# A change to a kernel

A Trainium2 kernel in raw Bass. Each change is traced through the code before it is run; then its result is given, and at the end why.

## The inputs

From the reference program:

~~~python
D_MODEL = 2048
BATCH = 1
SEQ = 256
DEPTH = 2
N_MIXERS = 2
N_GLA_LAYERS = (DEPTH + 1) // 2
N_FOX_LAYERS = DEPTH // 2
GLA_HEADS = 4
GLA_KEY_DIM = D_MODEL // 2
GLA_VAL_DIM = D_MODEL
GLA_HEAD_K = GLA_KEY_DIM // GLA_HEADS
GLA_HEAD_V = GLA_VAL_DIM // GLA_HEADS
GLA_GATE_RANK = 16
GLA_GATE_TEMP = 16.0
GLA_CHUNK = 64
GLA_IN = 2 * GLA_KEY_DIM + 2 * GLA_VAL_DIM + GLA_GATE_RANK
FOX_HEAD_DIM = 128
FOX_HEADS = D_MODEL // FOX_HEAD_DIM
FOX_BLOCK = 128
FOX_IN = 4 * D_MODEL + FOX_HEADS
D_FF = ((8 * D_MODEL + 2) // 3 + 255) // 256 * 256
RMS_EPS = 1e-6
kernel_name = "hybrid_gla_fox_interleaved"
_drawn_inputs = setup_inputs
def setup_inputs(seed: int = 0) -> dict:
    key = jax.random.key(seed)
    ks = jax.random.split(key, 17)
    f32 = jnp.float32
    def nrm(k, shape, scale):
        return jax.random.normal(k, shape, f32) * scale
    D = D_MODEL
    return {
        "x": nrm(ks[0], (BATCH, SEQ, D), 1.0),
        "norm_mix": 1.0 + nrm(ks[1], (DEPTH, D), 0.02),
        "norm_ffn": 1.0 + nrm(ks[2], (DEPTH, D), 0.02),
        "gla_w_in": nrm(ks[3], (N_GLA_LAYERS, D, GLA_IN), D ** -0.5),
        "gla_w_g2": nrm(ks[4], (N_GLA_LAYERS, GLA_GATE_RANK, GLA_KEY_DIM), GLA_GATE_RANK ** -0.5),
        "gla_b_g2": nrm(ks[5], (N_GLA_LAYERS, GLA_KEY_DIM), 0.02),
        "gla_o_gain": 1.0 + nrm(ks[6], (N_GLA_LAYERS, GLA_HEAD_V), 0.02),
        "gla_w_o": nrm(ks[7], (N_GLA_LAYERS, GLA_VAL_DIM, D), GLA_VAL_DIM ** -0.5),
        "fox_w_in": nrm(ks[8], (N_FOX_LAYERS, D, FOX_IN), D ** -0.5),
        "fox_b_f": 1.0 + nrm(ks[9], (N_FOX_LAYERS, FOX_HEADS), 0.1),
        "fox_q_gain": 1.0 + nrm(ks[10], (N_FOX_LAYERS, FOX_HEAD_DIM), 0.02),
        "fox_k_gain": 1.0 + nrm(ks[11], (N_FOX_LAYERS, FOX_HEAD_DIM), 0.02),
        "fox_w_o": nrm(ks[12], (N_FOX_LAYERS, D, D), D ** -0.5),
        "ffn_w_gate": nrm(ks[13], (DEPTH, D, D_FF), D ** -0.5),
        "ffn_w_up": nrm(ks[14], (DEPTH, D, D_FF), D ** -0.5),
        "ffn_w_down": nrm(ks[15], (DEPTH, D_FF, D), D_FF ** -0.5),
    }
def setup_inputs(seed=0):
    import zlib
    import numpy as np
    out = dict(_drawn_inputs(seed))
    spreads = {}
    factors = {'norm_ffn': 3.019,
     'gla_b_g2': 8.0,
     'gla_o_gain': 4.389,
     'fox_b_f': 36.2,
     'fox_q_gain': 32.992,
     'fox_k_gain': 34.592}
    for name, (base, spread) in spreads.items():
        noise = np.random.default_rng([zlib.crc32(name.encode()), seed]).standard_normal(out[name].shape)
        drawn = base * np.exp(spread * noise) if base else spread * noise
        out[name] = __import__('jax').numpy.asarray(drawn.astype(out[name].dtype))
    for name, factor in factors.items():
        out[name] = (out[name] * factor).astype(out[name].dtype)
    return out
~~~

## The kernel

This version passes the check below. Parts that the changes do not touch are left out, as marked.

~~~python
from contextlib import ExitStack
import numpy as np
import concourse.bass as bass
from concourse import mybir
F32 = mybir.dt.float32
F32R = mybir.dt.float32r
U32 = mybir.dt.uint32
ALU = mybir.AluOpType
ACT = mybir.ActivationFunctionType
AX = mybir.AxisListType
P = 128
Q = 32
SLOTS = 4
KC_CHUNK = 2
N = 512
TB = 2
# ... lines 17 to 19 left out
class Lin:
    def __init__(self, base, per=0, reg=None):
        self.base, self.per, self.reg = base, per, reg
    def __add__(self, k):
        return Lin(self.base + k, self.per, self.reg)
    def __mul__(self, k):
        return Lin(self.base * k, self.per * k, self.reg)
    def rounds(self):
        assert self.per % SLOTS == 0
        return Lin(self.base // SLOTS, self.per // SLOTS, self.reg)
    @property
    def v(self):
        return self.base if self.reg is None else self.reg * self.per + self.base
def wait(eng, sem, count):
    if count.reg is not None or count.base > 0:
        eng.wait_ge(sem, count.v)
def build(nc, x, norm_mix, norm_ffn, gla_w_in, gla_w_g2, gla_b_g2, gla_o_gain, gla_w_o,
          fox_w_in, fox_b_f, fox_q_gain, fox_k_gain, fox_w_o, w_gate, w_up, w_down, out):
    S, D = x.shape[1], x.shape[2]
    KC = D // P
    DT = D // N
    CH = KC // KC_CHUNK
# ... lines 42 to 49 left out
    GH = D // HV
# ... lines 51 to 63 left out
    G = {}
# ... lines 65 to 68 left out
        g += tiles
    SEVEN = 4
    ORDER = [("one", 0, j) for j in range(SEVEN, SEVEN + 6)]
    for j in range(SEVEN):
        ORDER += [("seven", 0, j), ("seven", 1, j)]
        if j + 1 < SEVEN:
            ORDER += [("one", 0, SEVEN + 6 + 4 * j + m) for m in range(4)]
    ORDER += [("one", 0, j) for j in range(SEVEN + 6 + 4 * (SEVEN - 1), HCH)]
    ORDER += [("one", 1, j) for j in range(SEVEN, HCH)]
# ... lines 78 to 92 stand in the diff
    def gate_chunk(c_up, i):
        return Lin(c_up + 2 * CH * i) if isinstance(i, int) else Lin(c_up, 2 * CH, i)
    LAST0 = max(n for n, (kind, t, j) in enumerate(ORDER) if t == 0 or kind == "seven")
    DONE = LAST0 + 5
    C_GV = C["gla_in"] + 2 * QT * CH
    C_FV = C["fox_in"] + 2 * DT * CH
    ctx = ExitStack()
    with ctx:
        def sb(name, shape, dt=F32):
            return ctx.enter_context(nc.sbuf_tensor(name, shape, dt))
        def sem(name):
            return ctx.enter_context(nc.semaphore(name))
# ... lines 105 to 111 left out
        xt_hi = sb("xt_hi", [P, KC, S], F32R)
        xt_lo = sb("xt_lo", [P, KC, S], F32R)
        raw = sb("raw", [P, SLOTS, KC_CHUNK * N])
        w_hi = sb("w_hi", [P, SLOTS, KC_CHUNK * N], F32R)
        w_lo = sb("w_lo", [P, SLOTS, KC_CHUNK * N], F32R)
# ... lines 117 to 140 left out
        base = -(-nc.sbuf_base // 512) * 512
        room = [0]
        def at(name, shape, offset, dt=F32):
            size = 4 * int(np.prod(shape[1:]))
            room[0] = max(room[0], offset + size)
            return nc.alloc_sbuf_tensor_at(name, shape, dt, offset=base + offset)
        K = 1024
        ht_hi = at("ht_hi", [P, HC, S], 0, F32R)
        ht_lo = at("ht_lo", [P, HC, S], 44 * K, F32R)
        hraw = at("ht_raw", [P, N // P, S], 88 * K)
# ... lines 151 to 174 left out
        ac = at("gla_ac", [P, GH, P], 86 * K)
# ... lines 176 to 182 left out
        fwn_hl = at("fox_wn_hl", [P, NCOLS], 68 * K, F32R)
        fz = at("fox_z", [FH, 5, S], 72 * K)
        psums = at("fox_sums", [P, 2, FH], 91 * K)
        prec = at("fox_rec", [P, 2, FH], 91 * K + 128)
        pmax = at("fox_max", [P, 2, 2], 91 * K + 256)
        assert base + room[0] <= nc.sbuf_usable_end, (base, room[0], nc.sbuf_usable_end)
        def over(name, shape, address, dt=F32):
            return nc.alloc_sbuf_tensor_at(name, shape, dt, offset=address)
        s_raw = [over(f"sum_raw{i}", [P, 2, 4, P], a) for i, a in enumerate(s_at)]
        s_lo = [over(f"sum_lo{i}", [P, 2, 4, P], a, F32R) for i, a in enumerate(s_at)]
        xt_half = 4 * KC * S // 2
        ht_sq = act[:, :, :].rearrange("p b n -> p (b n)").rearrange("p (j f) -> p j f", j=4)
        HQ = hraw[:, :, :].rearrange("p i (e c) -> p e i c", c=Q)
# ... lines 196 to 203 stand in the diff
        u_sum = over("product_sums", [P, 4, N], xt_at + 3 * xt_half)
        c_dram = nc.dram_tensor("minus_c", [FH, S], F32, kind="Internal").ap()
        acc = ctx.enter_context(nc.psum_tensor("acc", [P, 2, TB, N], F32))
        tp = ctx.enter_context(nc.psum_tensor("tp", [P, 4, S], F32))
        wk = ctx.enter_context(nc.psum_tensor("wk", [P, 2, N], F32))
        wk4 = wk[:, :, :].rearrange("p b (f t) -> p (b f) t", t=S)
        landed = [sem(f"chunk_landed_{s}") for s in range(SLOTS)]
        hi_done, lo_done, chunk_used = sem("hi_done"), sem("lo_done"), sem("chunk_used")
        x_landed = [sem(f"x_landed_{h}") for h in range(CH)]
# ... lines 213 to 248 left out
        diff_raw, diff_hi, diff_lo, diff_used = (sem("differences_made"), sem("differences_high"),
                                                 sem("differences_low"), sem("seven_products"))
        x_sum_raw, x_sum_hi, x_sum_lo = sem("x_sums_made"), sem("x_sums_high"), sem("x_sums_low")
        diff_part = sem("first_differences_made")
        moved = sem("squares_moved")
        p1_gate, gate_sums, gate_joined, up_joined = (sem("first_gate_product_read"), sem("gate_sums_made"),
                                                      sem("gate_joined"), sem("up_joined"))
        p1_read, u_made, x_joined = sem("first_product_read"), sem("product_sums_made"), sem("x_joined")
        seven_acc = [tp[:, 2 * i:2 * i + 2, :].rearrange("p a t -> p (a t)") for i in range(2)]             + [wk[:, i, :] for i in range(2)]
# ... lines 258 to 261 left out
        def _(sp):
# ... lines 263 to 274 left out
            def swiglu(layer, c_up, c_down):
                g_up = G[f"ffn{layer}"]
                def move(t):
# ... lines 278 to 281 left out
                    if t == 0:
                        sp.wait_ge(x_sum_raw, layer + 1)
                    elif t <= SEVEN // 2:
                        sp.wait_ge(sum_raw, layer * (SEVEN // 2) + t)
# ... lines 286 to 321 left out
        def _(pe):
            def turn(n, second=ident):
                wait(pe, tp_hi, n)
                wait(pe, tp_lo, n)
                wait(pe, staged, n + 1)
                for kk in range(N // P):
                    for b in range(TB):
                        last = pe.transpose(tp[:, kk, b * P:(b + 1) * P], stage[:, b, kk * P:(kk + 1) * P],
                                            (second if b else ident)[:, :])
                last.then_inc(turned, 1)
            def tile(pair, c, off, hi, lo, chunks=CH, turn_n=None, mid=None, before=None, ready=None,
                     rows_first=False, second=ident):
                for j in range(chunks):
                    if before is not None:
                        before(j)
                    if ready is not None and j == chunks - 2:
                        pe.wait_ge(tp_hi, ready)
                        pe.wait_ge(tp_lo, ready)
                    if j == 4:
                        if turn_n is not None:
                            turn(turn_n, second)
                        if mid is not None:
                            mid()
                    if j == 6 and turn_n is not None:
                        wait(pe, tp_hi, turn_n + 1)
                        wait(pe, tp_lo, turn_n + 1)
                    slot = (c.base + off + j) % SLOTS
                    wait(pe, lo_done, c + (off + j + 1))
                    order = [(r, b) for r in range(KC_CHUNK) for b in range(TB)]
                    if rows_first and j == chunks - 1:
                        order = [(r, b) for b in range(TB) for r in range(KC_CHUNK)]
                    for r, b in order:
                        k = j * KC_CHUNK + r
                        wh = w_hi[:, slot, r * N:(r + 1) * N]
                        wl = w_lo[:, slot, r * N:(r + 1) * N]
                        o = acc[:, pair, b, :]
                        xh, xl = hi[:, k, b * P:(b + 1) * P], lo[:, k, b * P:(b + 1) * P]
                        pe.matmul(o, xh, wh, start=(k == 0), stop=False)
                        pe.matmul(o, xh, wl, start=False, stop=False)
                        last = pe.matmul(o, xl, wh, start=False, stop=(k == chunks * KC_CHUNK - 1))
                        if rows_first and j == chunks - 1 and (r, b) == (KC_CHUNK - 1, 0):
                            last.then_inc(rows_summed, 1)
                    last.then_inc(chunk_used, 1)
            def three(o, xh, xl, wh, wl, start, stop):
                pe.matmul(o, xh, wh, start=start, stop=False)
                pe.matmul(o, xh, wl, start=False, stop=False)
                return pe.matmul(o, xl, wh, start=False, stop=stop)
            def seven_products(c, n, j, step, first, last, ends, layer):
# ... lines 370 to 372 left out
                block0, block1 = slice(0, P), slice(P, S)
                upper, lower = slice(0, N), slice(N, 2 * N)
                pe.wait_ge(lo_done, c + n + 2)
                if first:
                    pe.wait_ge(sum_lo, SEVEN // 2 * (layer + 1))
                three(seven_acc[0], ht_hi[:, k, block0], ht_lo[:, k, block0], w_hi[:, a, upper], w_lo[:, a, upper],
                      first, last)
                three(acc[:, 0, 0, :], ht_hi[:, k + 1, block0], ht_lo[:, k + 1, block0], w_hi[:, a, lower],
                      w_lo[:, a, lower], False, ends).then_inc(chunk_used, 1)
                three(acc[:, 1, 0, :], s_hi[i][:, jj, 3, :], s_lo[i][:, jj, 3, :], w_hi[:, b, lower],
                      w_lo[:, b, lower], first, False).then_inc(chunk_used, 1)
                pe.wait_ge(diff_lo, step + 1)
                three(seven_acc[1], s_hi[i][:, jj, 0, :], s_lo[i][:, jj, 0, :], d_hi[:, 0, :], d_lo[:, 0, :],
                      first, last)
                three(seven_acc[3], s_hi[i][:, jj, 2, :], s_lo[i][:, jj, 2, :], d_hi[:, 1, :], d_lo[:, 1, :],
                      first, last)
                three(seven_acc[2], s_hi[i][:, jj, 1, :], s_lo[i][:, jj, 1, :], d_hi[:, 2, :], d_lo[:, 2, :],
                      first, last)
                three(acc[:, 0, 1, :], ht_hi[:, k + 1, block1], ht_lo[:, k + 1, block1], d_hi[:, 3, :],
                      d_lo[:, 3, :], False, ends).then_inc(diff_used, 1)
            def gate_up(layer, c_up, i):
                c = gate_chunk(c_up, i)
                step = gate_step(layer, i)
                block0, block1 = slice(0, P), slice(P, S)
                upper, lower = slice(0, N), slice(N, 2 * N)
# ... lines 398 to 428 stand in the diff
                    c0 = c + pp * 2 * HCH
                    for n, (kind, t, j) in enumerate(ORDER):
                        if kind == "seven":
                            if t == 0:
                                seven_products(c0, n, j, down_step(layer, pp, j), j == 0,
                                               j == SEVEN - 1, n + 1 == LAST0, layer)
                            continue
                        if pp == 0 and t == 0 and j == HCH - 2:
# ... lines 437 to 445 left out
                        for r, b in order:
                            k = KC_CHUNK * j + r
                            rows, cols = slice(b * P, (b + 1) * P), slice(r * N, (r + 1) * N)
                            begins = r == 0 and (n == 0 or (t == 1 and b == 1 and j == SEVEN))
# ... lines 450 to 453 left out
                        last.then_inc(chunk_used, 1)
# ... lines 455 to 469 left out
            def out_and_ffn(c_o, g_o, c_up, g_up, c_down, g_down, second):
# ... lines 471 to 475 left out
                with pe.Fori(1, GU0) as i:
                    cc = Lin(c_up, 2 * CH, i)
# ... lines 478 to 486 left out
                pe.wait_ge(tp_hi, g_up + FT - 1)
                pe.wait_ge(tp_lo, g_up + FT - 1)
# ... lines 489 to 640 left out
            jobs[slots[first + 9]] = lambda: (pe.wait_ge(pT_done, FH), turn(Lin(fy)), pv(1))
# ... lines 642 to 649 left out
        def _(ac):
            chain = [0]
            def link(ins):
                ins.then_inc(act_chain, 1)
                chain[0] += 1
                ac.wait_ge(act_chain, chain[0])
            def hi(c, j):
# ... lines 657 to 659 left out
                wait(ac, chunk_used, cj + (1 - SLOTS))
                nc.scalar.activation(w_hi[:, slot, :], raw[:, slot, :], ACT.Copy).then_inc(hi_done, 1)
            def tile(c, off, empty, turned_tile=None, mid=None, chunks=CH, after_8=None, swapped_tile=None):
                for j in range(3):
                    hi(c, off + j)
                if empty is not None:
                    empty()
                for j in range(3, 7):
                    hi(c, off + j)
                if turned_tile is not None:
                    turned_tile()
                if mid is not None:
                    mid()
                hi(c, off + 7)
                if swapped_tile is not None:
                    swapped_tile()
                if chunks > CH:
                    if after_8 is not None:
                        after_8()
                    long_tail(c, off)
# ... lines 680 to 685 left out
            def sums_hi(i):
                ac.wait_ge(sum_raw, i + 1)
                nc.scalar.activation(s_hi[i % (SEVEN // 2)][:, :, :, :], s_raw[i % (SEVEN // 2)][:, :, :, :],
                                     ACT.Copy).then_inc(sum_hi, 1)
            def read_p1(g):
                ac.wait_ge(diff_used, down_step(g // (DT // 2), g % (DT // 2), SEVEN - 1) + 1)
                nc.scalar.activation(u_sum[:, 0, :], seven_acc[0], ACT.Copy).then_inc(p1_read, 1)
            def diff_high(step):
                ac.wait_ge(diff_raw, step + 1)
                nc.scalar.activation(d_hi[:, :, :], d_raw[:, :, :], ACT.Copy).then_inc(diff_hi, 1)
            def down(c, layer, events):
                for pp in range(DT // 2):
                    c0 = c + pp * 2 * HCH
                    for n, (kind, t, j) in enumerate(ORDER):
                        if (kind, t) == ("seven", 1):
                            slot = (c0 + n) % SLOTS
                            ac.wait_ge(landed[slot], (c0 + n) // SLOTS * 16 + 16)
                            ac.wait_ge(chunk_used, c0 + n + 1 - SLOTS)
                            nc.scalar.activation(w_hi[:, slot, N:2 * N], raw[:, slot, N:2 * N],
                                                 ACT.Copy).then_inc(hi_done, 1)
                            diff_high(down_step(layer, pp, j))
                        else:
                            hi(Lin(c0), n)
                        if (pp, n) in events:
                            events[pp, n]()
            def gate_up(layer, c_up, i, silu, turn):
                c = gate_chunk(c_up, i)
                for n, (kind, t, j) in enumerate(ORDER_GU):
                    if (kind, t) == ("seven", 1):
                        slot = (c.base + n) % SLOTS
                        wait(ac, landed[slot], (c + n).rounds() * 16 + 16)
# ... lines 717 to 735 stand in the diff
                    ac.wait_ge(staged, n + 1)
                elif t:
                    ac.wait_ge(squared, t)
                for b in range(TB):
                    last = nc.scalar.activation(act[:, b, :], src[:, b, :], ACT.Square,
                                                accum_out=sumsq[:, norm, b, t:t + 1])
                last.then_inc(squared, 1)
            def turn_x(n, gain, t, src=tp):
                ac.wait_ge(turned, n + 1)
                for kk in range(4):
                    k = 4 * t + kk
                    last = nc.scalar.activation(xt_hi[:, k, :], src[:, kk, :], ACT.Copy,
                                                scale=gcol[:, gain + k:gain + k + 1])
                last.then_inc(tp_hi, 1)
            def turn_h(layer, n, t):
                wait(ac, moved, (t + (layer * FT + 1)) * 256)
                dst = ht_hi[:, bass.ds(t.v * 4, 4), :] if t.reg is not None else ht_hi[:, 4 * t.base:4 * t.base + 4, :]
                nc.scalar.activation(dst.rearrange("p k (b i c) -> p (k b) i c", b=TB, c=Q), HQ,
                                     ACT.Copy).then_inc(tp_hi, 1)
            def turn_y(n, t, gain):
                ac.wait_ge(turned, n + 1)
                if gain is None:
                    nc.scalar.activation(yt_hi[:, 4 * t:4 * t + 4, :], tp[:, :, :], ACT.Copy).then_inc(tp_hi, 1)
# ... lines 759 to 763 left out
            def scaled(dst, pair, used, scale, func, done, free=None):
                wait(ac, chunk_used, used)
# ... lines 766 to 771 left out
            def narrow_split(src, hl, which):
                ac.wait_ge(narrow_landed[which], 16)
                nc.scalar.activation(hl[:, :], src[:, :], ACT.Copy).then_inc(narrow_hi, 1)
            def narrow_read(which):
                ac.wait_ge(narrow_mm, which + 1)
                nc.scalar.activation(narrow[:, :], wk[0:R, 0, 0:S], ACT.Copy)
                nc.scalar.activation(narrow_low[:, :], wk[Q:Q + R, 0, 0:S], ACT.Copy).then_inc(narrow_out, 1)
            def out_and_ffn(c_o, g_o, c_up, g_up, c_down, g_down, norm, first, first_turn, after):
# ... lines 780 to 785 left out
                def silu(i):
                    count = i if isinstance(i, int) else 0
                    reg = i is not None and not isinstance(i, int)
                    wait(ac, chunk_used, Lin(c_up + CH, 2 * CH, i) if reg else Lin(c_up + (2 * count + 1) * CH))
                    wait(ac, staged, Lin(g_up, 1, i) if reg else Lin(g_up + count))
                    if i is None:
                        ac.wait_ge(rstd_ready, norm + 1)
                    wait(ac, moved, gate_tile(layer, i or 0) * 256)
                    for b in range(TB):
                        last = nc.scalar.activation(act[:, b, :], acc[:, 0, b, :], ACT.Silu,
                                                    scale=rstd[:, norm, b:b + 1])
                    last.then_inc(gate_done, 1)
                tile(Lin(c_up), 0, lambda: squares(g_o + 3, norm, 3), lambda: turn_x(g_o + 3, gain, 3))
                layer = int(g_down is None)
                tile(Lin(c_up), CH, lambda: silu(None), lambda: x_sums_hi(layer))
                for i in range(1, 1 + SEVEN // 2):
                    cc = Lin(c_up + i * 2 * CH)
                    tile(cc, 0, None)
# ... lines 804 to 821 stand in the diff
                    events[pp, DONE] = lambda pp=pp: read_p1(layer * (DT // 2) + pp)
                if not layer:
                    gain = GAIN_MIX1
                    for t, pp, n in ((0, 0, DONE + 6), (1, 1, 4), (2, 1, DONE + 6)):
                        events[pp, n] = lambda t=t: squares(g_down + t, after, t)
                        events[pp, n + 6] = lambda t=t: turn_x(g_down + t, GAIN_MIX1, t, hraw)
                down(c_down, layer, events)
            def load_narrow(dst, src, which):
                ac.wait_ge(pad_made, 1 + which)
                ac.dma_start(dst[:, 0:KC * NW].rearrange("p (k r) -> p k r", r=NW)[:, :, 0:R],
                             src.rearrange("(k p) r -> p k r", p=P)).then_inc(narrow_landed[which], 16)
# ... lines 833 to 868 left out
            def gla_rstd():
# ... lines 870 to 872 left out
                nc.scalar.activation(grstd[:, 1:2], wk[:, 1, 1:2], ACT.Copy).then_inc(grstd_ready, 1)
# ... lines 874 to 877 left out
            def stage_qk(t):
                ac.wait_ge(chunk_used, C["gla_in"] + (t + 1) * CH)
# ... lines 880 to 885 left out
            def gate_weights():
                ac.wait_ge(small_landed, 64)
                nc.scalar.activation(w_g2s[:, :], w_g2[:, :], ACT.Copy).then_inc(g2_hi, 1)
# ... lines 889 to 958 left out
            def raw_squares(t):
                wait(ac, chunk_used, Lin(cf + (t.base + 1) * CH, t.per * CH, t.reg))
# ... lines 961 to 977 left out
            def scale_k(t):
# ... lines 979 to 983 left out
                nc.scalar.activation(s, s, ACT.Copy, scale=gqk[:, 0:1]).then_inc(k_scaled, 1)
# ... lines 985 to 988 left out
            ac.wait_ge(chunk_used, C["fox_in"])
# ... lines 990 to 1014 left out
            def prob_read(h0):
                for h in (h0, h0 + 1):
                    ac.wait_ge(prob_turned, h + 1)
                    src = tp[:, 2 * (h % 2):2 * (h % 2) + 2, :].rearrange("p a t -> p (a t)")
                    nc.scalar.activation(pT[:, h, :], src[:, 0:3 * P], ACT.Copy).then_inc(pT_done, 1)
# ... lines 1020 to 1044 left out
        def _(ve):
            chain = [0]
            def link(ins):
                ins.then_inc(dve_chain, 1)
                chain[0] += 1
                ve.wait_ge(dve_chain, chain[0])
            def lo(c, j):
                slot = (c.base + j) % SLOTS
                wait(ve, hi_done, c + (j + 1))
                nc.vector.tensor_tensor(w_lo[:, slot, :], raw[:, slot, :], w_hi[:, slot, :].bitcast(F32),
                                        ALU.subtract).then_inc(lo_done, 1)
            def tile(c, off, empty=None, turned_tile=None, mid=None, chunks=CH, late=None, swaps=None, after_8=None,
                     swapped_tile=None):
                for j in range(8):
                    lo(c, off + j)
                    if j == 2 and empty is not None:
                        empty()
                    if j == 3 and late is not None:
                        late()
                    if j == 6 and turned_tile is not None:
                        turned_tile()
                    if j == 6 and mid is not None:
                        mid()
                    if swaps is not None:
                        swaps(j)
                if swapped_tile is not None:
                    swapped_tile()
                if chunks > CH:
                    if after_8 is not None:
                        after_8()
                    with ve.Fori(0, 3) as i:
                        for j in range(SLOTS):
                            lo(Lin(c.base + off + 8, SLOTS, i), j)
                    for j in range(20, HCH):
                        lo(c, off + j)
            def add_x(n, m, pair, used, t, saved):
                ve.wait_ge(chunk_used, used)
# ... lines 1082 to 1086 left out
                nc.vector.tensor_tensor(stage[:, :, :], acc[:, pair, :, :], xres[:, :, t * N:(t + 1) * N],
                                        ALU.add).then_inc(staged, 1)
# ... lines 1089 to 1097 left out
            def swap_h(n, first, count):
# ... lines 1099 to 1102 left out
                src = stage[:, :, :].rearrange("p b (k c) -> p b k c", c=P)
# ... lines 1104 to 1115 left out
            def turn_h(layer, n, t):
                wait(ve, moved, (t + (layer * FT + 1)) * 256)
                wait(ve, tp_hi, n + 1)
                s = bass.ds(t.v * 4, 4) if t.reg is not None else slice(4 * t.base, 4 * t.base + 4)
                hi, low = (h[:, s, :].rearrange("p k (b i c) -> p (k b) i c", b=TB, c=Q) for h in (ht_hi, ht_lo))
                nc.vector.tensor_tensor(low, HQ, hi.bitcast(F32), ALU.subtract).then_inc(tp_lo, 1)
            def sums(i):
                src = hraw[:, :, :].rearrange("p i (j r b c) -> p r b j i c", r=KC_CHUNK, b=TB, c=Q)
                a11, a12, a21, a22 = (src[:, r, b] for b in range(TB) for r in range(KC_CHUNK))
                dst = s_raw[i % (SEVEN // 2)][:, :, :, :].rearrange("p j d (i c) -> p d j i c", c=Q)
                if i >= SEVEN // 2:
                    ve.wait_ge(diff_used, down_step(i // (SEVEN // 2) - 1, DT // 2 - 1, SEVEN - 1) + 1)
                nc.vector.tensor_tensor(dst[:, 2], a11, a21, ALU.subtract)
                link(nc.vector.tensor_tensor(dst[:, 0], a21, a22, ALU.add))
                link(nc.vector.tensor_tensor(dst[:, 1], dst[:, 0], a11, ALU.subtract))
                nc.vector.tensor_tensor(dst[:, 3], a12, dst[:, 1], ALU.subtract).then_inc(sum_raw, 1)
            def sums_lo(i):
                ve.wait_ge(sum_raw, i + 1)
                ve.wait_ge(sum_hi, i + 1)
                ii = i % (SEVEN // 2)
# ... lines 1136 to 1153 stand in the diff
                step = gate_step(layer, i)
                sums = gate_count(layer, i, 3)
                for n, (kind, t, j) in enumerate(ORDER_GU):
                    a = (c.base + n) % SLOTS
                    if (kind, t) == ("seven", 0):
# ... lines 1159 to 1179 stand in the diff
                        lo(c, n)
                    if n == 2:
# ... lines 1182 to 1192 stand in the diff
                                                ALU.add).then_inc(gate_sums, 1)
                        nc.vector.tensor_tensor(g_sum[:, 2, :], seven_acc[1], g_sum[:, 2, :], ALU.add)
# ... lines 1195 to 1204 stand in the diff
                assert b == a + 1
                ve.wait_ge(landed[a], (c + n) // SLOTS * 16 + 16)
                ve.wait_ge(landed[b], (c + n + 1) // SLOTS * 16 + 16)
                if step:
                    ve.wait_ge(diff_used, step)
                two = raw[:, b, :].rearrange("p (r n) -> p r n", n=N)
                link(nc.vector.tensor_tensor(d_raw[:, 0:2, :], two, raw[:, a:b + 1, 0:N], ALU.subtract))
                link(nc.vector.tensor_tensor(d_raw[:, 2, :], raw[:, b, N:2 * N], d_raw[:, 0, :], ALU.subtract))
                nc.vector.tensor_tensor(d_raw[:, 3, :], raw[:, a, N:2 * N], d_raw[:, 2, :],
                                        ALU.subtract).then_inc(diff_raw, 1)
            def join(g, t, part):
                p1, p5, p6, p7 = seven_acc
                x = [[xres[:, b, (t + i) * N:(t + i + 1) * N] for b in range(TB)] for i in range(2)]
                u = [u_sum[:, i, :] for i in range(4)]
                if part == 0:
                    ve.wait_ge(p1_read, g + 1)
                    nc.vector.tensor_tensor(x[0][0], x[0][0], u[0], ALU.add).then_inc(x_joined, 1)
                    nc.vector.tensor_tensor(u[0], p6, u[0], ALU.add).then_inc(u_made, 1)
                elif part == 1:
                    ve.wait_ge(u_made, 4 * g + 1)
                    nc.vector.tensor_tensor(u[1], p7, u[0], ALU.add).then_inc(u_made, 1)
                    nc.vector.tensor_tensor(u[2], p5, u[0], ALU.add).then_inc(u_made, 1)
                elif part == 2:
                    ve.wait_ge(u_made, 4 * g + 3)
                    nc.vector.tensor_tensor(u[3], p5, u[1], ALU.add).then_inc(u_made, 1)
                    nc.vector.tensor_tensor(x[0][1], x[0][1], u[1], ALU.add).then_inc(x_joined, 1)
                else:
                    ve.wait_ge(u_made, 4 * g + 4)
                    nc.vector.tensor_tensor(x[1][0], x[1][0], u[2], ALU.add).then_inc(x_joined, 1)
                    nc.vector.tensor_tensor(x[1][1], x[1][1], u[3], ALU.add).then_inc(x_joined, 1)
                    ve.wait_ge(x_joined, 4 * g + 4)
            def down(c, layer, events):
                for pp in range(DT // 2):
                    c0 = c + pp * 2 * HCH
                    for n, (kind, t, j) in enumerate(ORDER):
                        step = down_step(layer, pp, j)
                        if (kind, t) == ("seven", 0):
                            differences(c0, n, step)
                        if (kind, t) == ("seven", 1):
                            slot = (c0 + n) % SLOTS
                            ve.wait_ge(hi_done, c0 + n + 1)
                            nc.vector.tensor_tensor(w_lo[:, slot, N:2 * N], raw[:, slot, N:2 * N],
                                                    w_hi[:, slot, N:2 * N].bitcast(F32),
                                                    ALU.subtract).then_inc(lo_done, 1)
                            ve.wait_ge(diff_hi, step + 1)
                            nc.vector.tensor_tensor(d_lo[:, :, :], d_raw[:, :, :], d_hi[:, :, :].bitcast(F32),
                                                    ALU.subtract).then_inc(diff_lo, 1)
# ... lines 1252 to 1255 left out
            def turn_y(n, t, gain):
                ve.wait_ge(tp_hi, n + 1)
                if gain is None:
                    nc.vector.tensor_tensor(yt_lo[:, 4 * t:4 * t + 4, :], tp[:, :, :],
                                            yt_hi[:, 4 * t:4 * t + 4, :].bitcast(F32),
                                            ALU.subtract).then_inc(tp_lo, 1)
# ... lines 1262 to 1268 left out
            def narrow_split(src, hl, which):
                ve.wait_ge(narrow_hi, which + 1)
                w, v = (t[:, 0:KC * NW].rearrange("p (k r) -> p k r", r=NW) for t in (src, hl))
                nc.vector.tensor_tensor(v[:, :, Q:Q + R], w[:, :, 0:R], v[:, :, 0:R].bitcast(F32),
                                        ALU.subtract).then_inc(narrow_lo, 1)
            def sum_narrow(which):
                ve.wait_ge(narrow_out, which + 1)
                nc.vector.tensor_tensor(narrow[:, :], narrow[:, :], narrow_low[:, :],
                                        ALU.add).then_inc(narrow_sum, 1)
                ve.wait_ge(narrow_sum, which + 1)
            def out_and_ffn(c_o, g_o, c_up, g_up, c_down, g_down, m, norm, first, first_turn, saved):
# ... lines 1280 to 1288 left out
                def hidden(i):
                    wait(ve, chunk_used, Lin(c_up + (i.base + 1) * 2 * CH, i.per * 2 * CH, i.reg))
                    wait(ve, gate_done, i + ((norm // 2) * FT + 1))
                    wait(ve, turned, i + g_up)
# ... lines 1293 to 1318 left out
                def hidden_joined(i):
                    end = gate_chunk(c_up, i)
                    wait(ve, chunk_used, end)
                    wait(ve, gate_sums, gate_count(layer, i, 3))
                    nc.vector.tensor_tensor(g_sum[:, 2:4, :], acc[:, 1, :, :], g_sum[:, 2:4, :],
                                            ALU.add).then_inc(up_joined, 1)
                    wait(ve, gate_done, (Lin(i) if isinstance(i, int) else Lin(0, 1, i)) + layer * FT)
                    wait(ve, turned, (Lin(i) if isinstance(i, int) else Lin(0, 1, i)) + (g_up - 1))
                    wait(ve, up_joined, gate_count(layer, i))
# ... lines 1328 to 1337 left out
                for i in range(GU1, FT):
                    cc = Lin(c_up + 2 * CH * i)
# ... lines 1340 to 1376 left out
            def swap_qk(t, first, count):
# ... lines 1378 to 1380 left out
                src = stage[:, :, :].rearrange("p b (k c) -> p b k c", c=P)
# ... lines 1382 to 1464 left out
            def keep(m):
# ... lines 1466 to 1469 left out
                if m:
                    src = wk[:, 0, :].rearrange("p (h t) -> p h t", h=GH)
# ... lines 1472 to 1529 left out
            def swap_heads(t, first):
                if first == 0:
                    ve.wait_ge(fqk_staged, t + 1)
                src = stage[:, :, :].rearrange("p b (k c) -> p b k c", c=P)
# ... lines 1534 to 1637 left out
        def _(po):
            chain = [0]
            def link(ins):
                ins.then_inc(pool_chain, 1)
                chain[0] += 1
                po.wait_ge(pool_chain, chain[0])
# ... lines 1644 to 1679 left out
            for m, sign in ((len(LEVELS) - 1, 1), (len(LEVELS), -1)):
                link(nc.gpsimd.memset(masks[:, m, :], 1.0))
                last = nc.gpsimd.affine_select(out=masks[:, m, :], in_=masks[:, m, :], compare_op=ALU.is_ge, fill=0.0,
                                               base=-1, pattern=[[sign, P]], channel_multiplier=-sign)
# ... lines 1684 to 1772 left out
~~~

## The check

Each version is built for the chip and then run in the instruction-level simulator with its race detector on. The run must end, and the outputs must be finite and agree with the reference within bounds. A version can fail by a data race, a semaphore race, a deadlock, NaN or inf, wrong values, a read of memory that it has not written, or a refusal by the build. The simulator fills memory that was never written with NaN and refuses most reads of bytes that still belong to an earlier tile. The race detector takes semaphore waits and drains, with what follows from them, as order. Queue order serves between TensorE's matmuls and transposes, except in the row-tile case below; on another engine it does not order a compute instruction's write after an earlier compute instruction's read, whatever the distance. It also counts as data races, when nothing orders them, two engines on one PSUM bank and 32-partition quadrant, reads included; two matmuls from different row tiles of one tiling mode into one bank and quadrant; and two Pool instructions in which different Q7 cores both read or both write the same 16 partitions, the cores being counted from each operand's start partition. A wait on an engine's compute instruction covers its earlier compute instructions. Most reads of SBUF or PSUM bytes last written under another tensor's name are refused, padding included.

## Change 1, to the kernel above

~~~diff
--- before.py
+++ after.py
@@ -78,15 +78,18 @@
     assert len(ORDER) == 2 * HCH and SEVEN % 2 == 0
     SEVENS = [n for n, (kind, t, j) in enumerate(ORDER) if kind == "seven" and t == 0]
     GU0, GU1 = 3, FT - 1
-    GU = GU1 - GU0
-    ORDER_GU = [("one", 0, j) for j in range(1, 7)] + [("seven", 0, 0), ("seven", 1, 0), ("one", 0, 7)]         + [("one", 1, j) for j in range(1, CH)]
+    PAIRS = 2
+    GU = PAIRS * (GU1 - GU0)
+    ORDER_GU = [("one", 0, j) for j in range(2, 6)] + [("seven", 0, 0), ("seven", 1, 0), ("one", 0, 6), ("one", 0, 7),
+                                                       ("seven", 0, 1), ("seven", 1, 1)] \
+        + [("one", 1, j) for j in range(2, CH)]
     def down_step(layer, pp, j):
         return layer * (GU + DT // 2 * SEVEN) + GU + pp * SEVEN + j
     def gate_step(layer, i):
-        base = layer * (GU + DT // 2 * SEVEN) - GU0
-        return Lin(base + i) if isinstance(i, int) else Lin(base, 1, i)
+        base = layer * (GU + DT // 2 * SEVEN) - PAIRS * GU0
+        return Lin(base + PAIRS * i) if isinstance(i, int) else Lin(base, PAIRS, i)
     def gate_count(layer, i, per=1):
-        base = layer * GU - GU0
+        base = layer * (GU1 - GU0) - GU0
         return Lin((base + i) * per) if isinstance(i, int) else Lin(base * per, per, i)
     def gate_tile(layer, i):
         return Lin(layer * FT + i) if isinstance(i, int) else Lin(layer * FT, 1, i)
@@ -196,8 +199,8 @@
         g_hi = at("gate_diff_hi", [P, 4, N], 36 * K, F32R)
         g_lo = at("gate_diff_lo", [P, 4, N], 80 * K, F32R)
         g_raw, g_sum = at("gate_diff_raw", [P, 4, N], 80 * K), at("gate_product_sums", [P, 4, N], 80 * K)
-        xs_hi, xs_lo = (at(f"x_sum_{i}", [P, 4, P], (34 + 44 * (i == "lo")) * K, F32R) for i in ("hi", "lo"))
-        xs_raw = at("x_sum_raw", [P, 4, P], 78 * K)
+        xs_hi, xs_lo = (at(f"x_sum_{i}", [P, PAIRS, 4, P], (32 + 44 * (i == "lo")) * K, F32R) for i in ("hi", "lo"))
+        xs_raw = at("x_sum_raw", [P, PAIRS, 4, P], 76 * K)
         d_hi = over("diff_hi", [P, 4, N], xt_at + xt_half, F32R)
         d_lo = over("diff_lo", [P, 4, N], xt_at + 3 * xt_half, F32R)
         d_raw = over("diff_raw", [P, 4, N], xt_at + 3 * xt_half)
@@ -398,31 +401,32 @@
                 for n, (kind, t, j) in enumerate(ORDER_GU):
                     a = (c.base + n) % SLOTS
                     if kind == "seven" and t == 0:
-                        b = a + 1
+                        b, first, last = a + 1, j == 0, j == PAIRS - 1
+                        k = KC_CHUNK * j
                         wait(pe, lo_done, c + (n + 2))
-                        if isinstance(i, int):
+                        if isinstance(i, int) and first:
                             pe.wait_ge(x_sum_lo, layer + 1)
-                        three(seven_acc[0], xt_hi[:, 0, block0], xt_lo[:, 0, block0], w_hi[:, a, upper],
-                              w_lo[:, a, upper], True, True)
-                        three(acc[:, 0, 0, :], xt_hi[:, 1, block0], xt_lo[:, 1, block0], w_hi[:, a, lower],
-                              w_lo[:, a, lower], False, False).then_inc(chunk_used, 1)
-                        three(acc[:, 1, 0, :], xs_hi[:, 3, :], xs_lo[:, 3, :], w_hi[:, b, lower],
-                              w_lo[:, b, lower], True, False).then_inc(chunk_used, 1)
-                        wait(pe, diff_lo, step + 1)
-                        three(seven_acc[1], xs_hi[:, 0, :], xs_lo[:, 0, :], g_hi[:, 0, :], g_lo[:, 0, :], True, True)
-                        three(seven_acc[3], xs_hi[:, 2, :], xs_lo[:, 2, :], g_hi[:, 1, :], g_lo[:, 1, :], True, True)
-                        three(seven_acc[2], xs_hi[:, 1, :], xs_lo[:, 1, :], g_hi[:, 2, :], g_lo[:, 2, :], True, True)
-                        three(acc[:, 0, 1, :], xt_hi[:, 1, block1], xt_lo[:, 1, block1], g_hi[:, 3, :],
-                              g_lo[:, 3, :], False, False).then_inc(diff_used, 1)
+                        three(seven_acc[0], xt_hi[:, k, block0], xt_lo[:, k, block0], w_hi[:, a, upper],
+                              w_lo[:, a, upper], first, last)
+                        three(acc[:, 0, 0, :], xt_hi[:, k + 1, block0], xt_lo[:, k + 1, block0], w_hi[:, a, lower],
+                              w_lo[:, a, lower], False, last).then_inc(chunk_used, 1)
+                        three(acc[:, 1, 0, :], xs_hi[:, j, 3, :], xs_lo[:, j, 3, :], w_hi[:, b, lower],
+                              w_lo[:, b, lower], first, False).then_inc(chunk_used, 1)
+                        wait(pe, diff_lo, step + (j + 1))
+                        three(seven_acc[1], xs_hi[:, j, 0, :], xs_lo[:, j, 0, :], g_hi[:, 0, :], g_lo[:, 0, :], first, last)
+                        three(seven_acc[3], xs_hi[:, j, 2, :], xs_lo[:, j, 2, :], g_hi[:, 1, :], g_lo[:, 1, :], first, last)
+                        three(seven_acc[2], xs_hi[:, j, 1, :], xs_lo[:, j, 1, :], g_hi[:, 2, :], g_lo[:, 2, :], first, last)
+                        three(acc[:, 0, 1, :], xt_hi[:, k + 1, block1], xt_lo[:, k + 1, block1], g_hi[:, 3, :],
+                              g_lo[:, 3, :], False, last).then_inc(diff_used, 1)
                     elif kind == "one":
                         wait(pe, lo_done, c + (n + 1))
                         for r in range(KC_CHUNK):
                             for b in range(TB):
                                 k = KC_CHUNK * j + r
                                 rows, cols = slice(b * P, (b + 1) * P), slice(r * N, (r + 1) * N)
-                                begins = r == 0 and (n == 0 or (t == 1 and b == 1 and j == 1))
+                                begins = r == 0 and (n == 0 or (t == 1 and b == 1 and j == PAIRS))
                                 last = three(acc[:, t, b, :], xt_hi[:, k, rows], xt_lo[:, k, rows], w_hi[:, a, cols],
-                                             w_lo[:, a, cols], begins, j == CH - 1 and r == KC_CHUNK - 1)
+                                             w_lo[:, a, cols], begins, n == 2 * CH - 1 and r == KC_CHUNK - 1)
                         last.then_inc(chunk_used, 1)
             def down(c, layer, ready):
                 for pp in range(DT // 2):
@@ -717,19 +721,20 @@
                         wait(ac, chunk_used, c + (n + 1 - SLOTS))
                         nc.scalar.activation(w_hi[:, slot, N:2 * N], raw[:, slot, N:2 * N],
                                              ACT.Copy).then_inc(hi_done, 1)
-                        wait(ac, diff_raw, gate_step(layer, i) + 1)
+                        wait(ac, diff_raw, gate_step(layer, i) + (j + 1))
                         nc.scalar.activation(g_hi[:, :, :], g_raw[:, :, :], ACT.Copy).then_inc(diff_hi, 1)
                     else:
                         hi(c, n)
+                    if n == 1:
+                        silu()
                     if n == 12:
-                        wait(ac, diff_used, gate_step(layer, i) + 1)
+                        turn()
+                    if n == 14:
+                        wait(ac, diff_used, gate_step(layer, i) + PAIRS)
                         nc.scalar.activation(g_sum[:, 0, :], seven_acc[0], ACT.Copy).then_inc(p1_gate, 1)
-                    if n == 14:
-                        silu()
-                        turn()
             def x_sums_hi(layer):
                 ac.wait_ge(x_sum_raw, layer + 1)
-                nc.scalar.activation(xs_hi[:, :, :], xs_raw[:, :, :], ACT.Copy).then_inc(x_sum_hi, 1)
+                nc.scalar.activation(xs_hi[:, :, :, :], xs_raw[:, :, :, :], ACT.Copy).then_inc(x_sum_hi, 1)
             def squares(n, norm, t):
                 src = stage[:, :, :] if n is not None else xres[:, :, t * N:(t + 1) * N]
                 if n is not None:
@@ -804,18 +809,18 @@
                     tile(cc, CH, lambda: silu(i), lambda: turn_h(layer, Lin(g_up - 1 + i), Lin(i - 1)))
                     sums_hi(layer * (SEVEN // 2) + i - 1)
                 assert GU0 == 1 + SEVEN // 2
-                def silu_joined(i):
-                    wait(ac, gate_joined, gate_count(layer, i) + 1)
+                def silu_joined(i, k):
+                    wait(ac, gate_joined, gate_count(layer, i) + (k + 1))
                     for b in range(TB):
                         last = nc.scalar.activation(act[:, b, :], act[:, b, :], ACT.Silu,
                                                     scale=rstd[:, norm, b:b + 1])
                     last.then_inc(gate_done, 1)
-                gate_up(layer, c_up, GU0, lambda: silu_joined(GU0), lambda: turn_h(layer, Lin(g_up - 1 + GU0), Lin(GU0 - 1)))
+                gate_up(layer, c_up, GU0, lambda: None, lambda: turn_h(layer, Lin(g_up - 1 + GU0), Lin(GU0 - 1)))
                 with ac.Fori(GU0 + 1, GU1) as i:
-                    gate_up(layer, c_up, i, lambda: silu_joined(i), lambda: turn_h(layer, Lin(g_up - 1, 1, i), Lin(-1, 1, i)))
+                    gate_up(layer, c_up, i, lambda: silu_joined(i, -1), lambda: turn_h(layer, Lin(g_up - 1, 1, i), Lin(-1, 1, i)))
                 for i in range(GU1, FT):
                     cc = Lin(c_up + i * 2 * CH)
-                    tile(cc, 0, None)
+                    tile(cc, 0, (lambda: silu_joined(GU1, -1)) if i == GU1 else None)
                     tile(cc, CH, lambda: silu(i), lambda: turn_h(layer, Lin(g_up - 1 + i), Lin(i - 1)))
                 events = {(0, 10): lambda: turn_h(layer, Lin(g_up + FT - 1), Lin(FT - 1))}
                 for pp in range(DT // 2):
@@ -1136,18 +1141,20 @@
                 nc.vector.tensor_tensor(s_lo[ii][:, :, :, :], s_raw[ii][:, :, :, :], s_hi[ii][:, :, :, :].bitcast(F32),
                                         ALU.subtract).then_inc(sum_lo, 1)
             def x_sums(layer):
-                x4 = hraw[:, 0:KC_CHUNK, :]
-                link(nc.vector.tensor_tensor(x4, xt_hi[:, 0:KC_CHUNK, :].bitcast(F32),
-                                             xt_lo[:, 0:KC_CHUNK, :].bitcast(F32), ALU.add))
-                a11, a12, a21, a22 = (hraw[:, r, b * P:(b + 1) * P] for b in range(TB) for r in range(KC_CHUNK))
-                nc.vector.tensor_tensor(xs_raw[:, 2, :], a11, a21, ALU.subtract)
-                link(nc.vector.tensor_tensor(xs_raw[:, 0, :], a21, a22, ALU.add))
-                link(nc.vector.tensor_tensor(xs_raw[:, 1, :], xs_raw[:, 0, :], a11, ALU.subtract))
-                nc.vector.tensor_tensor(xs_raw[:, 3, :], a12, xs_raw[:, 1, :], ALU.subtract).then_inc(x_sum_raw, 1)
+                both = slice(0, PAIRS * KC_CHUNK)
+                link(nc.vector.tensor_tensor(hraw[:, both, :], xt_hi[:, both, :].bitcast(F32),
+                                             xt_lo[:, both, :].bitcast(F32), ALU.add))
+                src = hraw[:, both, :].rearrange("p (j r) (b t) -> p j r b t", r=KC_CHUNK, t=P)
+                a11, a12, a21, a22 = (src[:, :, r, b, :] for b in range(TB) for r in range(KC_CHUNK))
+                nc.vector.tensor_tensor(xs_raw[:, :, 2, :], a11, a21, ALU.subtract)
+                link(nc.vector.tensor_tensor(xs_raw[:, :, 0, :], a21, a22, ALU.add))
+                link(nc.vector.tensor_tensor(xs_raw[:, :, 1, :], xs_raw[:, :, 0, :], a11, ALU.subtract))
+                nc.vector.tensor_tensor(xs_raw[:, :, 3, :], a12, xs_raw[:, :, 1, :],
+                                        ALU.subtract).then_inc(x_sum_raw, 1)
             def x_sums_low(layer):
                 ve.wait_ge(x_sum_raw, layer + 1)
                 ve.wait_ge(x_sum_hi, layer + 1)
-                nc.vector.tensor_tensor(xs_lo[:, :, :], xs_raw[:, :, :], xs_hi[:, :, :].bitcast(F32),
+                nc.vector.tensor_tensor(xs_lo[:, :, :, :], xs_raw[:, :, :, :], xs_hi[:, :, :, :].bitcast(F32),
                                         ALU.subtract).then_inc(x_sum_lo, 1)
             def gate_up(layer, c_up, i, hidden, turn, swap):
                 c = gate_chunk(c_up, i)
@@ -1159,21 +1166,21 @@
                         b = a + 1
                         wait(ve, landed[a], (c + n).rounds() * 16 + 16)
                         wait(ve, landed[b], (c + (n + 1)).rounds() * 16 + 16)
-                        wait(ve, diff_used, step)
+                        wait(ve, diff_used, step + j)
                         two = raw[:, b, :].rearrange("p (r n) -> p r n", n=N)
                         nc.vector.tensor_tensor(g_raw[:, 0:2, :], two, raw[:, a:b + 1, 0:N],
                                                 ALU.subtract).then_inc(diff_part, 1)
-                        wait(ve, diff_part, gate_count(layer, i, 2) + 1)
+                        wait(ve, diff_part, gate_count(layer, i, 2 * PAIRS) + (2 * j + 1))
                         nc.vector.tensor_tensor(g_raw[:, 2, :], raw[:, b, N:2 * N], g_raw[:, 0, :],
                                                 ALU.subtract).then_inc(diff_part, 1)
-                        wait(ve, diff_part, gate_count(layer, i, 2) + 2)
+                        wait(ve, diff_part, gate_count(layer, i, 2 * PAIRS) + (2 * j + 2))
                         nc.vector.tensor_tensor(g_raw[:, 3, :], raw[:, a, N:2 * N], g_raw[:, 2, :],
                                                 ALU.subtract).then_inc(diff_raw, 1)
                     if (kind, t) == ("seven", 1):
                         wait(ve, hi_done, c + (n + 1))
                         nc.vector.tensor_tensor(w_lo[:, a, N:2 * N], raw[:, a, N:2 * N],
                                                 w_hi[:, a, N:2 * N].bitcast(F32), ALU.subtract).then_inc(lo_done, 1)
-                        wait(ve, diff_hi, step + 1)
+                        wait(ve, diff_hi, step + (j + 1))
                         nc.vector.tensor_tensor(g_lo[:, :, :], g_raw[:, :, :], g_hi[:, :, :].bitcast(F32),
                                                 ALU.subtract).then_inc(diff_lo, 1)
                     else:
@@ -1182,11 +1189,11 @@
                         hidden()
                     if n == 3:
                         swap()
-                    if n == 12:
+                    if n == 14:
                         wait(ve, p1_gate, gate_count(layer, i) + 1)
                         nc.vector.tensor_tensor(g_sum[:, 2, :], seven_acc[2], g_sum[:, 0, :],
                                                 ALU.add).then_inc(gate_sums, 1)
-                    if n == 13:
+                    if n == 15:
                         wait(ve, moved, gate_tile(layer, i) * 256)
                         wait(ve, gate_sums, sums + 1)
                         nc.vector.tensor_tensor(g_sum[:, 1, :], seven_acc[3], g_sum[:, 2, :],
@@ -1195,10 +1202,10 @@
                         wait(ve, gate_sums, sums + 2)
                         nc.vector.tensor_tensor(g_sum[:, 3, :], seven_acc[1], g_sum[:, 1, :],
                                                 ALU.add).then_inc(gate_sums, 1)
-                        wait(ve, chunk_used, c + 9)
+                        wait(ve, chunk_used, c + 10)
                         nc.vector.tensor_tensor(act[:, :, :], acc[:, 0, :, :], g_sum[:, 0:2, :],
                                                 ALU.add).then_inc(gate_joined, 1)
-                    if n == 14:
+                    if n == 12:
                         turn()
             def differences(c, n, step):
                 a, b = (c + n) % SLOTS, (c + n + 1) % SLOTS
~~~

### Trace

1. Hunks in order.
- Constants: `PAIRS = 2`, `GU = PAIRS * (GU1 - GU0)`, a new `ORDER_GU`, a rescaled `gate_step`, and `gate_count` rewritten with the same values.
- Addresses: `xs_hi` moves to 32K, `xs_lo` and `xs_raw` to 76K. Each is now `[P, 2, 4, P]`, 4 KiB per partition.
- PE `gate_up`: two seven-steps, start/stop by `first`/`last`, `xs_*[:, j, ...]`, `begins` on `j == PAIRS`.
- ACT `gate_up`: `silu()` at n == 1, `turn()` at n == 12, the `diff_used` wait and P1 copy at n == 14.
- ACT `silu_joined(i, k)` and its callers, including the first tile of GU1.
- DVE `x_sums` and `x_sums_low`: four k rows, 4-D patterns.
- DVE `gate_up`: `diff_used`, `diff_part` and `diff_hi` counts by j; join work at n == 14 and 15; `chunk_used` c+10; `turn()` at n == 12.

2. Sizes. D_FF = 5632, so FT = 11, HC = 44, HCH = 22, CH = 8, and GU1 = 10. `gate_up` runs for i = 3..9. The order is: n 0..3 are ones j 2..5; n 4,5 the seven j=0; n 6,7 ones 6,7; n 8,9 the seven j=1; n 10..15 are t=1, j 2..7. That is 16 chunks, as before. If c is a multiple of 4, both sevens use slots 0 and 1, so `b = a + 1` holds; c advances by 16 per trip.

3. Counters. `gate_step` for i=3 gives layer base + 0, for i=9 base + 12, and the last step ends at 14 = GU, where `down_step` begins. `gate_count` runs 0..6 in layer 0 and starts at 7 in layer 1. `diff_part` gets two increments per seven, four per trip; waits are 4m+1, 4m+2, 4m+3, 4m+4. These match.

4. PSUM starts. Does the second seven clear a partial sum? `seven_acc` uses `first, last`, so j=0 starts and j=1 adds. `acc[:, 0, b]` starts at n == 0. `acc[:, 1, 0]` starts at seven j=0, and `acc[:, 1, 1]` starts at t=1, b=1, j=2. Every bank starts once.

5. Difference buffers. Seven j=1 rewrites `g_raw`, which shares 80K with `g_lo`. `wait(ve, diff_used, step + j)` at j=1 needs the j=0 PE products done. ACT then rewrites `g_hi` after `diff_raw` step+2, which follows that wait. The reuse is ordered.

6. Join. `wait(ve, chunk_used, c + 10)` is met at the `acc[:, 1, 0]` product, before the last `acc[:, 0, 1]` product of seven j=1. Is `acc[:, 0, 1]` then read too early? At n == 14 ACT waits `diff_used` at `gate_step + PAIRS` and increments `p1_gate`; DVE waits `p1_gate` at its n == 14, before the n == 15 join. `diff_used` sits on that very `acc[:, 0, 1]` product, so the join is covered. The same wait protects `g_lo` from the `g_sum` writes.

7. Silu move. For trip i, `silu_joined(i, -1)` waits `gate_joined >= gate_count(i)`, the previous trip's join, and `hidden_joined` waits `gate_done` at i + layer*FT. For i = 3 there is no silu, since tiles 0..2 have already given three. GU1 = 10 takes the ninth trip's silu in its first tile. No cycle appears: DVE n=15 joins, then ACT n=1 of the next trip runs silu, then the hidden step follows.

8. `x_sums`. `hraw` has four k rows, all now written; `if t == 0: sp.wait_ge(x_sum_raw, layer + 1)` guards the first move into it. The `(j r)` split gives k = 2j + r, agreeing with `xt_hi[:, k, ...]` on PE. `xs_raw` reaches 76K, inside `fox_z` (72K to 77K), a buffer of the earlier mixer; its last use is in left-out lines.

9. The new address against `ht`. `ht_hi` has 1 KiB per k row, so `turn_h` for tile t writes 4t K to 4t K + 4K. Tile 8 is 32K..36K, exactly all of `xs_hi`. In `ht_lo`, tile 8 is 44K + 32K = 76K..80K, exactly `xs_lo`. The ACT call in trip i passes `Lin(-1, 1, i)`, tile i-1. In trip i = 9 it is tile 8. Trips 3..8 write tiles 2..7, below 32K, which is clear.

10. So in trip 9, are the PE reads of `xs_hi[:, 1, ...]` over before ACT's `turn()` at n == 12? Before the change ACT waited `diff_used` at n == 12 and turned at n == 14, after the sole seven. Now the turn stands at n == 12 and the `diff_used` wait at n == 14. What ACT has waited by its turn:
- `hi(c, 12)`: `chunk_used` c + 12 - 3 = c + 9.
- `diff_raw` step + 2, from n == 9.
- `moved` for tile 8, inside `turn_h`.

11. Does `chunk_used >= c + 9` cover the reads? PE has used chunks 0..7 (c+8); the ninth increment is on the `acc[:, 0, 0]` product of seven j=1, using `xt_hi`. After it come the `acc[:, 1, 0]` product reading `xs_hi[:, 1, 3]`, then `wait(pe, diff_lo, step + 2)` and the three products reading `xs_hi[:, 1, 0]`, `[:, 1, 2]`, `[:, 1, 1]`. All are later than the increment, so it does not cover them.

12. Does another wait cover them? `diff_raw` step+2 comes from DVE after `diff_used >= step + 1`, only the j=0 products. `moved` for tile 8 comes from copying squares staged early in the trip; the printed SP conditions are `x_sum_raw` for t == 0 and `sum_raw` for t <= 2, neither concerning t = 8. SP's remaining lines are left out, but none of the printed waits carries step + 2 of `diff_used`. ACT's first such wait is at n == 14, after the write.

13. DVE's side. At n == 12 it runs `lo(c, 12)`, with `hi_done` c+13 from ACT's `hi(c, 12)`, then `turn()`, with `moved` and `tp_hi`. It writes `ht_lo` tile 8 over `xs_lo`, which PE reads in the same products. Its first `p1_gate` wait is at n == 14, again too late. DVE issued `g_lo` at n == 9, and PE's difference products start only after it, so they can be running while ACT goes through hi 10, 11, 12. The overlap is physically plausible too, in both layers.

14. Ranking. Counts, PSUM starts and the join close. The write of `ht` tile 8 over the x sums in trip 9 is not ordered after the second seven's reads. If the write landed first, PE would also read bytes under another tensor's name, but the missing order exists on every schedule and should be reported first as a data race on SBUF. The forecast is a race between ACT's `turn_h` (or DVE's) and the PE products on `xs_hi`/`xs_lo`.

Verdict before the run: it fails with a data race (chance of passing: 12 in 100).

### Result

The version read memory that it had not written, or went out of bounds.

~~~text
RuntimeError: Attempt to read data for sbuf tensor x_sum_hi_96 (id: 86) accessed memory that's potentially conflicting with
  - ht_hi_49 (line 149, 
~~~

## Trying a fix

Steps 9 to 12 found this fault. The message shows a read of `x_sum_hi` meeting `ht_hi` (line 149) before its text is cut: tile 8's 32K..36K. ACT needs `diff_used` at `gate_step + PAIRS` before `turn()`; `tp_hi` then carries that order to DVE.

~~~diff
--- before.py
+++ after.py
@@ -729,7 +729,7 @@
                         silu()
                     if n == 12:
+                        wait(ac, diff_used, gate_step(layer, i) + PAIRS)
                         turn()
                     if n == 14:
-                        wait(ac, diff_used, gate_step(layer, i) + PAIRS)
                         nc.scalar.activation(g_sum[:, 0, :], seven_acc[0], ACT.Copy).then_inc(p1_gate, 1)
             def x_sums_hi(layer):
~~~

The last product of the second seven increments `diff_used` after every read of the x sums, so both halves of tile 8 follow them. No cycle appears: PE needs `lo_done` c + 10 and `diff_lo` step + 2, which ACT and DVE serve by n == 9. The P1 copy stays behind the same wait. The main risk is a hidden second fault, such as the larger `hraw` or `xs_raw` ranges meeting earlier mixer buffers in layer 1. Chance of passing: 83 in 100.

The patched version passed the check.

The run confirms that `turn()` behind the `diff_used` wait clears the refusal and that no second fault or deadlock shows in the check; the patched version was not run on a chip. It is a cure, and `turn()` stays at n == 12 on both engines. The same `gate_up` code serves trips 3 to 9, so the trips that write tiles 2 to 7, clear of the x sums, now wait before their turn too. DVE needs no edit.

## Why change 1 failed

The deciding rule is the check's: most reads of SBUF or PSUM bytes last written under another tensor's name are refused, as this one was. Before the change the `diff_used` wait at n == 12 came before ACT's turn at n == 14, so tile 8 could not land until the only seven's reads had ended. DVE's turn followed through `tp_hi`. A chip could be harmed: by the Trainium skill's architecture page, engines are ordered only by semaphores, so PE could multiply hidden values.

The trace in hindsight. Steps 9 to 12 reached the cause with the right bytes, trip and missing wait. The false step is 14: "the missing order exists on every schedule and should be reported first as a data race". It assumed, without checking, that the race report comes before the ownership refusal. Step 14 named that refusal, then set it aside.

The printed code pointed to it. After PE's ninth `chunk_used` increment of the trip, four more PE groups read `xs_hi`, three of them behind `wait(pe, diff_lo, step + (j + 1))`. That wait needs DVE to finish the `w_lo` half and then `g_lo`. ACT's `hi` calls for 10 to 12 show a wait on `chunk_used`, likely with one on `landed` in the left-out lines, and none on `diff_lo`. A write landing before the last reads was therefore likely, though exact timing is not fixed by the printed lines.

Step 13 is right that DVE's turn is also too early, but did not draw that it already follows ACT's through `tp_hi`. That is why the patched version needs one wait on ACT and nothing on DVE. The counts in steps 3, 6 and 11 recount correctly.

To carry over. When a write moves ahead of a semaphore wait, compute which overlaid buffer it hits in each loop trip and which reads that wait covered. If the late reader uses another tensor name, weigh whether the write can land first, since the simulator then refuses most such reads.
